# A change to a kernel

A Trainium2 kernel in Tile for eight cores. Each change is traced through the code before it is run; then its result is given, and at the end why.

## The inputs

From the reference program:

~~~python
D_MODEL = 2048
BATCH = 1
SEQ = 512
DEPTH = 1
HG_WIDTH = 1024
HG_HEADS = 8
HG_HEAD_DIM = HG_WIDTH // HG_HEADS
HG_CHUNK = 32
RW_WIDTH = 1024
RW_HEAD_DIM = 64
RW_HEADS = RW_WIDTH // RW_HEAD_DIM
RW_DECAY_LORA = 64
RW_AAA_LORA = 64
RW_MV_LORA = 32
RW_GATE_LORA = 160
RW_SHIFT_WIDTH = 3 * RW_WIDTH + RW_DECAY_LORA + RW_AAA_LORA + RW_GATE_LORA
IN_WIDTH = 4 * HG_WIDTH + RW_SHIFT_WIDTH + 2 * D_MODEL
IN_SPLITS = (HG_WIDTH, 2 * HG_WIDTH, 3 * HG_WIDTH, 4 * HG_WIDTH,
             4 * HG_WIDTH + RW_SHIFT_WIDTH, 4 * HG_WIDTH + RW_SHIFT_WIDTH + D_MODEL)
RW_SPLITS = (RW_WIDTH, 2 * RW_WIDTH, 3 * RW_WIDTH, 3 * RW_WIDTH + RW_DECAY_LORA,
             3 * RW_WIDTH + RW_DECAY_LORA + RW_AAA_LORA)
N_GROUPS = 4
EXPERTS_PER_GROUP = 8
N_EXPERTS = N_GROUPS * EXPERTS_PER_GROUP
TOP_K_IN_GROUP = 2
D_EXPERT = 512
DISPATCH_BLOCK = 128
NORM_EPS = 1e-6
RW_GN_EPS = 64e-5
kernel_name = 'hybrid_hgrn2_rwkv7_hier_moe'
~~~

The reference program's inputs, by name, type and shape, before any split over the cores:

~~~text
x: bfloat16 [1, 512, 2048]
norm_mix_w: bfloat16 [1, 2048]
w_in: bfloat16 [1, 2048, 11552]
hgrn_lb_raw: bfloat16 [1, 1024]
hgrn_onorm_w: bfloat16 [1, 128]
rw_mu: bfloat16 [1, 3360]
rw_w0: bfloat16 [1, 1024]
rw_w_up: bfloat16 [1, 64, 1024]
rw_a0: bfloat16 [1, 1024]
rw_a_up: bfloat16 [1, 64, 1024]
rw_g_up: bfloat16 [1, 160, 1024]
rw_k_k: bfloat16 [1, 1024]
rw_k_a: bfloat16 [1, 1024]
rw_r_k: bfloat16 [1, 16, 64]
rw_ln_w: bfloat16 [1, 1024]
rw_ln_b: bfloat16 [1, 1024]
rw_v0: bfloat16 [0, 1024]
rw_v_down: bfloat16 [0, 1024, 32]
rw_v_up: bfloat16 [0, 32, 1024]
w_branch_hg: bfloat16 [1, 1024, 2048]
w_branch_rw: bfloat16 [1, 1024, 2048]
w_out: bfloat16 [1, 2048, 2048]
norm_ffn_w: bfloat16 [1, 2048]
router_group_w: bfloat16 [1, 2048, 4]
router_group_b: bfloat16 [1, 4]
router_expert_w: bfloat16 [1, 2048, 32]
router_expert_b: bfloat16 [1, 32]
expert_w_gate: bfloat16 [1, 32, 2048, 512]
expert_w_up: bfloat16 [1, 32, 2048, 512]
expert_w_down: bfloat16 [1, 32, 512, 2048]
final_norm_w: bfloat16 [2048]
~~~

## The kernel

This version passes the check below. Parts that the changes do not touch are left out, as marked.

~~~python
from contextlib import ExitStack
import concourse.bass as bass
from concourse import mybir
DT = mybir.dt
F32, F32R, BF16, F16 = DT.float32, DT.float32r, DT.bfloat16, DT.float16
A = mybir.AluOpType
AF = mybir.ActivationFunctionType
AX = mybir.AxisListType
G8 = [list(range(8))]
W0C = 0.6065306597126334
ALL = ("core_a", "core_b", "hbm")
CAP = 64
NT = 512
def input_shard_spec():
    return {
        "rw_w_up": (None, None, ALL),
        "rw_a_up": (None, None, ALL),
        "rw_g_up": (None, None, ALL),
        "rw_w0": (None, ALL),
        "rw_a0": (None, ALL),
        "rw_k_k": (None, ALL),
        "rw_k_a": (None, ALL),
# ... lines 23 to 32 left out
        "expert_w_up": (None, ALL, None, None),
        "expert_w_down": (None, ALL, None, None),
        "final_norm_w": (ALL,),
    }
class Mem:
    G = 128
    def __init__(self, pool, size):
        self.pool, self.n = pool, size // self.G
        self.t = [0] * self.n
        self.clock, self.count = 0, 0
        self.small = 17 * 1024 // self.G
        self.where = {}
    def tile(self, shape, dt, name, top=False):
        size = 1
        for d in shape[1:]:
            size *= d
        nb = -(-size * mybir.dt.size(dt) // self.G)
        best = None
        small = nb * self.G <= 1024
        step = 1 if small else min(max(nb // 16 * 16, 16), 64)
        lo, hi = (0, self.small) if small else (self.small, self.n)
        for i in range(lo, hi - nb + 1, step):
            w = self.t[i:i + nb]
            if None in w:
                continue
            a, b = i, i + nb
            while a > lo and self.t[a - 1] is not None:
                a -= 1
            while b < hi and self.t[b] is not None:
                b += 1
            c = (max(w) > self.clock - 8, b - a - nb if min(i - a, b - i - nb) == 0 else self.n, max(w))
            if best is None or c < best[0]:
                best = (c, i)
        if best is None:
            raise ValueError(f"no room for {name}: {nb * self.G} B; live: " + str(sorted(((k[1], k[0]) for k in self.where.values()), reverse=True)))
        i = best[1]
        self.t[i:i + nb] = [None] * nb
        self.count += 1
        tl = self.pool.tile(shape, dt, name=f"{name}_{self.count}", offset=i * self.G)
        self.where[id(tl)] = (name, nb * self.G, i, nb, tl)
        return tl
    def free(self, *tiles):
        self.clock += 1
        for tl in tiles:
            _, _, i, nb, _ = self.where.pop(id(tl))
            self.t[i:i + nb] = [self.clock] * nb
def _b3(ap, shape):
    return ap.broadcast_to(shape)
class _InOrder:
    def __init__(self, tc, eng, dep):
        self.tc, self.eng, self.dep, self.on, self.last = tc, eng, dep, False, None
    def start(self):
        self.on, self.last = True, None
    def stop(self):
        self.on = False
    def __getattr__(self, name):
        f = getattr(self.eng, name)
        if not callable(f):
            return f
        def call(*a, **k):
            i = f(*a, **k)
            if self.on and hasattr(i, "ins"):
                if self.last is not None:
                    self.tc.add_manual_dep(i.ins, self.last.ins.name, self.dep)
                self.last = i
            return i
        return call
def _build(tc, ins, outs, dbg=None):
    nc = tc.nc
    V, S, P, T, Q = nc.vector, nc.scalar, nc.gpsimd, nc.tensor, nc.sync
    out = outs[0]
    pid = Q.partition_id()
    pidv = V.partition_id()
    nosync = mybir.DependencyInfo(mybir.DependencyClass.NoSync, mybir.DependencyReason.DATA)
    V = _InOrder(tc, V, nosync)
    LUT = (AF.Exp, AF.Ln, AF.Sigmoid, AF.Tanh, AF.Silu)
    lut = {"load": None, "users": []}
    sync = mybir.DependencyInfo(mybir.DependencyClass.Sync, mybir.DependencyReason.DATA)
    def after(inst, earlier):
        tc.add_manual_dep(inst.ins, earlier.ins.name, sync)
    bulk = []
    def load(dst, src):
        d = Q.dma_start(dst, src)
        if len(bulk) >= 3:
            after(d, bulk[-3])
        bulk.append(d)
        return d
    def table(name):
        ld = S.preload_act_table_set(name)
        for u in lut["users"]:
            tc.add_manual_dep(ld.ins, u.ins.name, nosync)
        if lut["load"] is not None and not lut["users"]:
            tc.add_manual_dep(ld.ins, lut["load"].ins.name, nosync)
        lut["load"], lut["users"] = ld, []
    def act(o, i, f, **k):
        a = S.activation(o, i, f, **k)
        if f in LUT:
            tc.add_manual_dep(a.ins, lut["load"].ins.name, nosync)
            lut["users"].append(a)
        return a
    pin = {"on": True, "last": None}
    def pe(i):
        if pin["on"]:
            if pin["last"] is not None:
                tc.add_manual_dep(i.ins, pin["last"].ins.name, nosync)
            pin["last"] = i
        return i
    def mm(o, l, r, start=True, stop=True, **k):
        return pe(T.matmul(o, l, r, start=start, stop=stop, **k))
    def note(name, ap):
        if dbg is not None:
            dbg(nc, name, ap)
    w_in = ins["w_in"][0].rearrange("(k p) c -> p k c", p=128)
    with ExitStack() as st:
        enter = st.enter_context
        mem = Mem(enter(tc.tile_pool(name="mem", bufs=1)), 207 * 1024)
        free = mem.free
        psz = enter(tc.tile_pool(name="psz", bufs=2, space=bass.MemoryType.PSUM))
        psa = enter(tc.tile_pool(name="psa", bufs=4, space=bass.MemoryType.PSUM))
        pss = enter(tc.tile_pool(name="pss", bufs=2, space=bass.MemoryType.PSUM))
        def bank(pool=None, dt=F32):
            return (pool or psa).tile([128, 512], dt, name="bank")
        def f32t(name, dt=F32, shape=None):
            return mem.tile(shape or [128, NT], dt, name=name)
        wnr = mem.tile([32, 128], BF16, name="wnr")
        prow = mem.tile([12, 128], BF16, name="prow")
        P.memset(prow[:], 0.0)
        xt = mem.tile([128, 4, 2048], BF16, name="xt")
# ... lines 161 to 163 left out
        for i in range(4):
            bulk.append((S if i % 2 else Q).dma_start(xt[:, :, i * 512:(i + 1) * 512], xv[:, :, i * 512:(i + 1) * 512]))
        mu = ins["rw_mu"]
        Q.dma_start(prow[0:3, :], mu[0, 0:3072].rearrange("(j c) -> j c", j=3)[:, bass.ds(pid * 128, 128)])
        Q.dma_start(prow[11:12, 0:36], mu[:, bass.ds(pid * 36 + 3072, 36)])
        lup = mem.tile([36, 10, 128], BF16, name="lup")
        P.memset(lup[:, 0:6, :], 0.0)
# ... lines 171 to 177 left out
        def load_z(i):
            name, off, m, stride = z_tiles[i]
            w = mem.tile([128, 16, m], BF16, name="wz")
            load(w[:], w_in[:, :, bass.ds(pid * stride + off, m)])
            if m > 128:
                wtile[name + "0"], wtile[name + "1"] = w[:, :, 0:128], w[:, :, 128:256]
                gates.append(w)
            else:
                wtile[name] = w
        gates = []
        for i in range(6):
            load_z(i)
        table("natural_log_exp_and_others")
        identf = mem.tile([128, 128], F32, name="identf")
        P.memset(identf[:], 0.0)
        P.affine_select(identf[:], identf[:], pattern=[[-1, 128]], compare_op=A.not_equal, fill=1.0, base=0, channel_multiplier=1)
        identb = mem.tile([128, 128], BF16, name="identb")
        P.tensor_copy(identb[:], identf[:])
        ones = mem.tile([128, 128], F32, name="ones")
        V.memset(ones[:], 1.0)
        eps = mem.tile([128, 2], F32, name="eps")
        V.memset(eps[:, 0:1], 1e-6)
        V.memset(eps[:, 1:2], 64e-5)
        wn = mem.tile([128, 2, 16], F32, name="wn")
        cols = mem.tile([128, 12], F32, name="cols")
        for i, src in enumerate((ins["rw_w0"][:, :], ins["rw_a0"][:, :], ins["rw_k_k"][:, :], ins["rw_k_a"][:, :], ins["rw_r_k"][0].rearrange("(o h) d -> o (h d)", o=1),
                                 ins["rw_ln_w"][:, :], ins["rw_ln_b"][:, :], ins["hgrn_onorm_w"][:, :])):
            P.dma_start(prow[3 + i:4 + i, :], src)
        P.dma_start(lup[:, 0, :], ins["rw_w_up"][0, 0:36, :])
        P.dma_start(lup[0:28, 1, :], ins["rw_w_up"][0, 36:64, :])
# ... lines 208 to 212 left out
        warm = mem.tile([128, 512], BF16, name="warm")
# ... lines 214 to 217 left out
        def dummy(n):
            pb = bank()
            for _ in range(n):
                mm(pb[:], warm[:, 0:128], warm[:])
# ... lines 222 to 224 left out
        xT = mem.tile([128, 16, NT], F16, name="xT")
        ssq = mem.tile([128, 4, 4], F32, name="ssq")
        junk = [mem.tile([128, 512], BF16, name="junk") for _ in range(2)]
        vchain = []
        def inorder(i):
            if vchain:
                tc.add_manual_dep(i.ins, vchain[-1].ins.name, nosync)
            vchain.append(i)
        def square(q, i, on_act):
            xq = xt[:, i, q * 512:(q + 1) * 512]
            if on_act:
                act(junk[0][:], xq, AF.Square, accum_out=ssq[:, i, q:q + 1])
            else:
                inorder(V.scalar_tensor_tensor(junk[1][:], xq, 1.0, xq, A.mult, A.mult, accum_out=ssq[:, i, q:q + 1]))
        for q in range(4):
            for k in range(4 * q, 4 * q + 4):
# ... lines 241 to 243 left out
                inorder(V.tensor_scalar(xT[:, k, :], pb[:], wn[:, 0, k:k + 1], None, A.mult))
            for i in range(4 if q < 3 else 1):
                square(q, i, True)
        for i in range(1, 4):
            square(3, i, False)
        ssum = mem.tile([128, 4], F32, name="ssum")
        V.tensor_reduce(ssum[:], ssq[:], AX.X, A.add)
        free(*junk, xt)
        lnv = mem.tile([128, 4], F32, name="lnv")
        act(lnv[:], ssum[:], AF.Ln, scale=1.0 / 2048, bias=eps[:, 0:1])
        rs1 = mem.tile([128, 4], F32, name="rs1")
        act(rs1[:], lnv[:], AF.Exp, scale=-0.5)
        pb = bank(pss, BF16)
        pe(T.transpose(pb[:, 0:12], prow[:], identb[0:12, 0:12]))
        V.tensor_copy(cols[:], pb[:, 0:12])
        free(wnr, prow, ssq, ssum, lnv)
        wlo = wtile["lo"]
        plo = bank(psz)
        for k in range(16):
            mm(plo[0:36, :], wlo[:, k, :], xT[:, k, :], start=(k == 0), stop=(k == 15))
        Rbc = mem.tile([128, NT], F32, name="Rbc")
        def make_rbc():
            pr = bank(pss)
            for i in range(4):
                mm(pr[:, i * 128:(i + 1) * 128], rs1[:, i:i + 1].broadcast_to([128, 128]), identf[:])
            V.tensor_copy(Rbc[:], pr[:])
        MU_R, MU_K, MU_V, W0, A0, KK, KA, RK, LNW, LNB, ON, MU_L = [cols[:, i:i + 1] for i in range(12)]
        omc = mem.tile([128, 12], F32, name="omc")
        P.tensor_scalar(omc[:], cols[:], -1.0, 1.0, A.mult, A.add)
        gi = mem.tile([36, 8], F32, name="gi")
        P.iota(gi[:], pattern=[[36, 8]], base=0, channel_multiplier=1, allow_small_or_imprecise_dtypes=True)
        lk = mem.tile([36, 8], F32, name="lk")
        V.tensor_copy(lk[:, 0:1], gi[:, bass.ds(pidv, 1)])
# ... lines 277 to 283 left out
        identh = mem.tile([128, 128], F16, name="identh")
        P.tensor_copy(identh[:], identf[:])
        onesr = mem.tile([128, 128], F32R, name="onesr")
        P.tensor_copy(onesr[:], ones[:])
        bo = mem.tile([128, 128], F32, name="bo")
# ... lines 289 to 291 left out
        blk1 = mem.tile([128, 128], F32R, name="blk1")
        P.tensor_copy(blk1[:], bo[:])
        cen = mem.tile([128, 128], F32, name="cen")
        P.tensor_scalar(cen[:], bo[:], -1.0 / 64, None, A.mult)
        P.tensor_tensor(cen[:], cen[:], identf[:], A.add)
        tri = mem.tile([128, 128], F32, name="tri")
        mask2 = mem.tile([128, 2, 64], F32, name="mask2")
        maskX = mem.tile([128, 64], F32, name="maskX")
        id2 = mem.tile([128, 64], F32, name="id2")
        id2h = mem.tile([128, 64], F16, name="id2h")
        def halves(dst, src):
            for h in range(2):
                hs = slice(64 * h, 64 * h + 64)
                P.tensor_copy(dst[hs], src[hs, hs])
        P.affine_select(tri[:], ones[:], pattern=[[1, 128]], compare_op=A.is_ge, fill=0.0, base=-1, channel_multiplier=-1)
        halves(mask2[:, 0, :], tri)
        ub = mem.tile([128, 128], BF16, name="ub")
        P.tensor_copy(ub[:], tri[:])
        P.affine_select(tri[:], ones[:], pattern=[[1, 128]], compare_op=A.is_ge, fill=0.0, base=0, channel_multiplier=-1)
        halves(mask2[:, 1, :], tri)
        maskH = mem.tile([128, 128], F32, name="maskH")
        P.tensor_copy(maskH[:], tri[:])
        for j in range(3):
            P.memset(maskH[32 * j:32 * j + 32, 32 * (j + 1):128], 0.0)
        P.affine_select(tri[:], ones[:], pattern=[[-1, 128]], compare_op=A.is_ge, fill=0.0, base=-1, channel_multiplier=1)
        halves(maskX[:], tri)
        halves(id2[:], identf)
        halves(id2h[:], identf)
        ob = mem.tile([128, 128], BF16, name="ob")
        P.tensor_copy(ob[:], ones[:])
        free(tri)
        sga = mem.tile([128, 4, NT], F16, name="sga")
        zt = {}
        def evac(name, pz, m, pad=0, oap=None):
            o = None
            if oap is None:
                o = mem.tile([m, NT + pad], F32, name="z_" + name)
                oap = o[:, pad:]
                if pad:
                    P.memset(o[:, 0:1], 0.0)
            with tc.high_priority():
                V.tensor_tensor(oap, pz[0:m, :], Rbc[0:m, :], A.mult)
            if name[0] != "g":
                free(wtile[name])
            return o
        def proj(name, pad=0):
            m = wtile[name].shape[2]
            pz = bank(psz)
            for k in range(16):
                mm(pz[0:m, :], wtile[name][:, k, :], xT[:, k, :], start=(k == 0), stop=(k == 15))
            return evac(name, pz, m, pad)
        def shift(z, m, muc, omc_, o):
            t = mem.tile([m, NT], F32, name="sh_t")
            act(t[:], z[:, 1:], AF.Copy, scale=omc_)
            V.scalar_tensor_tensor(o, z[:, 0:NT], muc, t[:], A.mult, A.add)
            free(t)
        c3 = lambda ap: ap.rearrange("p (c t) -> p c t", t=64)
        table("sigmoid_and_others")
        with tc.high_priority():
            pzk = bank(psz)
# ... lines 352 to 356 left out
            lv = mem.tile([36, NT], F32, name="lv")
            shift(zl, 36, MU_L[0:36], omc[0:36, 11:12], lv[:])
            lsg = mem.tile([36, NT], F32, name="lsg")
            act(lsg[:], lv[:], AF.Sigmoid, scale=lk[:, 3:4])
            V.tensor_scalar(lsg[:], lsg[:], lk[:, 4:5], lk[:, 5:6], A.mult, A.add)
            lo16 = mem.tile([36, NT], F16, name="lo16")
            V.scalar_tensor_tensor(lo16[:], lv[:], lk[:, 7:8], lsg[:], A.mult, A.add)
            free(zl, lv, lsg)
            L = mem.tile([36, 8, NT], F16, name="L")
            cl = tc.collective(replica_groups=G8, shared_outs=[L[:]], sems=1)
            cc = cl.__enter__()
            inc = cc.remote_dma_broadcast_einops(L[:], lo16[:], remote_sem=cc.sems[0], repeat="R p f -> S p R f")
        zk = evac("k", pzk, 128, 1)
        kv = f32t("kv")
        shift(zk, 128, MU_K, omc[:, 1:2], kv[:])
        sqk = f32t("sqk", F32R)
        act(sqk[:], kv[:], AF.Square, scale=KK)
        free(zk)
        zr = proj("r", 1)
# ... lines 376 to 386 left out
        zf = proj("f")
        cc.wait_inc(cc.sems[0], inc, acquire=[L[:]])
        cl.__exit__(None, None, None)
        anchor = []
        def lora_up(sl):
            p_ = bank()
            for n, (j, r) in enumerate(sl):
                last = mm(p_[:], lup[:, j, :], L[:, r, :], start=(n == 0), stop=(n == len(sl) - 1))
            anchor.append(last)
            return p_
        sgw = f32t("sgw")
        act(sgw[:], lora_up([(0, 0), (1, 1)])[:], AF.Sigmoid, bias=W0)
        av = f32t("av")
        act(av[:], lora_up([(2, 1), (3, 2), (4, 3)])[:], AF.Sigmoid, bias=A0)
        gv = f32t("gv")
        act(gv[:], lora_up([(5, 3), (6, 4), (7, 5), (8, 6), (9, 7)])[:], AF.Copy)
        free(L, lo16, lup)
        note("gv", gv)
        note("av", av)
        note("sgw", sgw)
        table("natural_log_exp_and_others")
        W = [{"g": [], "u": [], "d": []} for _ in range(4)]
        def load_e(e, parts="gud", dep=None, qs=range(4)):
            src = {"g": ins["expert_w_gate"][0, e].rearrange("(k p) f -> p k f", p=128), "u": ins["expert_w_up"][0, e].rearrange("(k p) f -> p k f", p=128)}
            w = W[e]
            for nm in parts.replace("d", ""):
                for q in qs:
                    t = mem.tile([128, 4, 512], BF16, name="we" + nm)
                    d = load(t[:], src[nm][:, 4 * q:4 * q + 4, :])
                    w[nm].append(t)
                    if dep is not None:
                        after(d, dep)
            for q in range(4 if "d" in parts else 0):
                t = mem.tile([128, 2048], BF16, name="wed")
                d = load(t[:], ins["expert_w_down"][0, e, 128 * q:128 * q + 128, :])
                w["d"].append(t)
                if dep is not None:
                    after(d, dep)
        load_z(6)
        load_e(0, "g")
        load_z(7)
        load_z(8)
        load_e(0, "u")
        load_z(9)
        load_e(0, "d")
        Ls = f32t("Ls", shape=[128, NT + 1])
        P.memset(Ls[:, 0:1], 0.0)
        zer = f32t("zer")
        P.memset(zer[:], 0.0)
        V.tensor_tensor_scan(Ls[:, 1:], sgw[:], zer[:], 0.0, A.add, A.add)
        free(sgw, zer)
        L3, Lp3 = c3(Ls[:, 1:]), c3(Ls[:, 0:NT])
        mid = L3[:, :, 31:32]
# ... lines 440 to 442 left out
        E65 = f32t("E65", shape=[128, 8, 65])
        act(E65[:], Lm[:], AF.Exp, scale=-W0C)
        Em = f32t("Em", shape=[128, 8, 64])
        act(Em[:], Lm[:, :, 1:], AF.Exp, scale=W0C)
        rn = f32t("rn")
        act(sc[:], sc[:], AF.Ln)
        act(rn[:], sc[:], AF.Exp, scale=-0.5)
        kk = f32t("kk")
        V.scalar_tensor_tensor(kk[:], kv[:], KK, rn[:], A.mult, A.mult)
# ... lines 452 to 454 left out
        AR = f32t("AR", shape=[128, 8, 2, 64])
# ... lines 456 to 466 left out
        mgl = mem.tile([128, 7], F32, name="mgl")
        V.tensor_tensor(mgl[:].unsqueeze(2), L3[:, 1:8, 31:32], L3[:, 0:7, 31:32], A.subtract)
        mgc = mem.tile([128, 7], F32, name="mgc")
        act(mgc[:], mgl[:], AF.Exp, scale=-W0C)
        free(Ls, Lm, kk, kka, Em, E65)
        zi = proj("i")
        queue = []
        def want(name, **k):
            queue.append({"name": name, "k": 0, "arg": k})
        def fill(n):
            while n > 0 and queue:
                f = queue[0]
                w = wtile[f["name"]]
                if f["k"] == 0:
                    f["pz"] = bank(psz)
                mm(f["pz"][:], w[:, f["k"], :], xT[:, f["k"], :], start=(f["k"] == 0), stop=(f["k"] == 15))
                f["k"] += 1
                n -= 1
                if f["k"] == 16:
                    queue.pop(0)
                    zt[f["name"]] = evac(f["name"], f["pz"], 128, **f["arg"])
# ... lines 488 to 493 left out
        b8 = lambda p_: p_[:].rearrange("p (c t) -> p c t", t=64)
        def each(p_, l, r, cs=range(8), start=True, stop=True):
            for c in cs:
                for hs in H2:
                    mm(p_[hs, c * 64:(c + 1) * 64], l(hs, c), r(hs, c), start=start, stop=stop)
        def tr64(src):
            p_ = bank()
            for c in range(8):
                for hs in H2:
                    pe(T.transpose(p_[hs, c * 64:(c + 1) * 64], src(hs, c), identf[hs, hs]))
            return b8(p_)
        XT = f32t("XT", F16, [128, 8, 64])
        X = f32t("X", F16, [128, 8, 64])
        RbT = f32t("RbT", shape=[128, 8, 64])
        AKR = f32t("AKR", shape=[128, 8, 2, 64])
        RHS = f32t("RHS", shape=[128, 8, 128])
# ... lines 510 to 516 left out
        def g_ar():
            act(RHS[:, :, 0:64], tr64(lambda hs, c: AR[hs, c, 0, :]), AF.Copy)
        def g_vk():
            act(Vk[:], tr64(lambda hs, c: c3(vv[:])[hs, c, :]), AF.Copy)
        def g_bk():
            act(Bk[:], tr64(lambda hs, c: Bt[hs, c, :]), AF.Copy)
        def g_kk():
            act(Kk[:], tr64(lambda hs, c: Kt[hs, c, :]), AF.Copy)
        def g_ak(g):
            pm = bank()
            for c in range(4):
                for hs in H2:
                    mm(pm[hs, c * 128:(c + 1) * 128], Kt[hs, g * 4 + c, :], AR[hs, g * 4 + c, :, :].rearrange("p a t -> p (a t)"))
            V.tensor_tensor(AKR[:, g * 4:g * 4 + 4, :, :], pm[:].rearrange("p (c a t) -> p c a t", c=4, a=2), _b3(mask2[:].unsqueeze(1), [128, 4, 2, 64]), A.mult)
        def g_rb():
            pt = bank()
            each(pt, lambda hs, c: Bt[hs, c, :], lambda hs, c: AR[hs, c, 1, :])
            V.tensor_tensor(RbT[:], b8(pt), _b3(mask2[:, 1:2, :], [128, 8, 64]), A.mult)
        def g_akv():
            pt = bank()
            each(pt, lambda hs, c: AKR[hs, c, 0, :], lambda hs, c: Vk[hs, c, :])
            act(RHS[:, :, 64:128], b8(pt), AF.Copy)
        between = [[g_vk, lambda: fill(3)], [lambda: g_ak(0)], [lambda: fill(5), lambda: g_ak(1)], [g_ar], [g_akv]]
        g_rb()
        TT = f32t("TT", F16, [128, 8, 64])
        V.tensor_tensor(TT[:], XT[:], _b3(id2h[:].unsqueeze(1), [128, 8, 64]), A.add)
        for j in range(5):
# ... lines 544 to 548 left out
            if not last:
# ... lines 550 to 552 left out
                if j % 2:
                    act(XTn[:], b8(p2), AF.Copy)
                else:
                    V.tensor_copy(XTn[:], b8(p2))
            for g in between[j]:
                g()
            p3 = bank()
            each(p3, lambda hs, c: Xn[hs, c, :], lambda hs, c: TT[hs, c, :])
            TTn = f32t("TT", F32 if last else F16, [128, 8, 64])
            V.tensor_tensor(TTn[:], b8(p3), TT[:], A.add)
            free(X, TT)
            if not last:
                free(XT)
                XT = XTn
            X, TT = Xn, TTn
# ... lines 568 to 570 left out
        WU = f32t("WU", shape=[128, 8, 128])
        for g in range(2):
            pm = bank()
            for c in range(4):
                for hs in H2:
                    mm(pm[hs, c * 128:(c + 1) * 128], TT[hs, g * 4 + c, :], RHS[hs, g * 4 + c, :])
            src = pm[:].rearrange("p (c t) -> p c t", t=128)
            if g:
                act(WU[:, 4:8, :], src, AF.Copy)
            else:
                V.tensor_copy(WU[:, 0:4, :], src)
        free(TT, RHS)
        g_kk()
        fill(3)
        MT = f32t("MT", shape=[128, 8, 64])
        PS = f32t("PS", shape=[128, 8, 64])
        Qp = f32t("Qp", shape=[128, 8, 64])
        pn = bank()
        for c in range(7):
            for hs in H2:
                mm(pn[hs, c * 64:(c + 1) * 64], Bk[hs, c, :], WU[hs, c, 64:128], stop=False)
            for hs in H2:
                mm(pn[hs, c * 64:(c + 1) * 64], Kk[hs, c, :], Vk[hs, c, :], start=False)
        V.tensor_tensor(PS[:, 1:8, :], b8(pn)[:, 0:7, :], _b3(mgc[:].unsqueeze(2), [128, 7, 64]), A.mult)
        pm = bank()
# ... lines 596 to 602 left out
        b3 = lambda pm: pm[:].rearrange("p (b t) -> p b t", t=128)
        def trans(src):
            pt = bank()
            for b in range(4):
                pe(T.transpose(pt[:, b * 128:(b + 1) * 128], src[:, b * 128:(b + 1) * 128], identf[:]))
            return b3(pt)
        def sigm(z, o):
            V.tensor_scalar(o, z, -44.0, None, A.max)
            act(o, o, AF.Exp, scale=-1.0)
            act(o, o, AF.Ln, bias=ones[:, 0:1])
            act(o, o, AF.Exp, scale=-1.0)
# ... lines 614 to 655 left out
        def h_v():
            act(hvtok[:], trans(zi), AF.Copy)
        def h_k():
            act(hktok[:], trans(hks), AF.Copy)
        def h_sc():
            psc = bank()
            for b in range(4):
                mm(psc[:, b * 128:(b + 1) * 128], hkt[:, b * 128:(b + 1) * 128], hqt[:, b * 128:(b + 1) * 128])
            V.tensor_tensor(scT[:], b3(psc), _b3(maskH[:].unsqueeze(1), [128, 4, 128]), A.mult)
        def h_ds():
            for j in range(4):
                pd = bank()
                js = slice(j * 32, j * 32 + 32)
                for b in range(4):
                    mm(pd[:, b * 128:(b + 1) * 128], hktok[js, b, :], hvtok[js, b, :])
                nb = 4 if j < 3 else 3
                act(Sh[:].rearrange("p (b j) v -> p b j v", j=4)[:, 0:nb, j + 1, :] if j < 3 else Sh[:, 4:16:4, :], b3(pd)[:, 0:nb, :], AF.Copy)
        def h_hop(c):
            V.scalar_tensor_tensor(Sh[:, c, :], Sh[:, c - 1, :].bitcast(F32), e3[:, (c - 1) * 32 + 31:(c - 1) * 32 + 32], Sh[:, c, :].bitcast(F32), A.mult, A.add)
        pY = bank(pss)
        def y_part(n):
            for c in range(8) if n < 2 else range(1, 8):
                for hs in H2:
                    l, r = ((Vk[hs, c, :], AKR[hs, c, 1, :]), (WU[hs, c, 64:128], RbT[hs, c, :]), (PS[hs, c, :], Qp[hs, c, :]))[n]
                    mm(pY[hs, c * 64:(c + 1) * 64], l, r, start=(n == 0 and c == 0), stop=(n == 2 and c == 7), skip_group_check=True)
        wbh = mem.tile([128, 8, 256], BF16, name="wbh")
        wbr = mem.tile([128, 8, 256], BF16, name="wbr")
        wo = mem.tile([128, 16, 256], BF16, name="wo")
        xo = mem.tile([128, 4, 256], BF16, name="xo")
# ... lines 685 to 697 left out
        Y = f32t("Y")
# ... lines 699 to 712 left out
        Yh = mem.tile([128, 8, NT], F16, name="Yh")
        Yw = mem.tile([128, 8, NT], F16, name="Yw")
        GA = "R p f -> S p R f"
        c1 = ExitStack()
        cc = c1.enter_context(tc.collective(replica_groups=G8, shared_outs=[Yh[:], Yw[:]], sems=2))
        nsem = [0]
        def send(cc, dst, src, pat=GA):
            s = cc.sems[nsem[0]]
            nsem[0] += 1
            inc = cc.remote_dma_broadcast_einops(dst, src, remote_sem=s, **pat if isinstance(pat, dict) else {"repeat": pat})
            return lambda: cc.wait_inc(s, inc, acquire=[dst])
        load_e(1, "u")
        pc_ = bank()
# ... lines 726 to 737 left out
        yr = mem.tile([128, NT], F16, name="yr")
# ... lines 739 to 759 left out
        O = f32t("O")
# ... lines 761 to 766 left out
        yh = mem.tile([128, NT], F16, name="yh")
# ... lines 768 to 772 left out
        rwb = mem.tile([128, 2, 36], BF16, name="rwb")
        wfo = mem.tile([128, 2], BF16, name="wfo")
        rbb = mem.tile([128, 36], BF16, name="rbb")
        fwr = mem.tile([128, 256], BF16, name="fwr")
# ... lines 777 to 782 left out
        rwf = mem.tile([128, 2, 36], F32, name="rwf")
        wff = mem.tile([128, 2], F32, name="wff")
        rbf = mem.tile([128, 36], F32, name="rbf")
        fwb = mem.tile([128, 256], F32, name="fwb")
# ... lines 787 to 791 left out
        iot4 = mem.tile([128, CAP, 4], F16, name="iot4")
        P.iota(iot4[:], pattern=[[1, CAP], [0, 4]], base=0, channel_multiplier=0, allow_small_or_imprecise_dtypes=True)
        tw = mem.tile([128, 4, 4, 2], F16, name="tw")
        P.iota(tw[:], pattern=[[128, 4], [0, 8]], base=0, channel_multiplier=1, allow_small_or_imprecise_dtypes=True)
        iot = mem.tile([128, CAP], F32, name="iot")
# ... lines 797 to 804 left out
        PAY = 2 * 336
# ... lines 806 to 808 left out
        Mg = [mem.tile([128, 8, NT], F16, name=f"Mg{i}") for i in range(2)]
# ... lines 810 to 813 left out
        mgs = [mem.tile([128, 2, 256], F16, name=f"mgs{i}") for i in range(2)]
        tabs = [mem.tile([128, 2, 256], F32, name="tab") for _ in range(2)]
# ... lines 816 to 829 left out
        Hall = [mem.tile([128, 8, 512], BF16, name=f"Hall{i}") for i in range(2)]
        Sall = [mem.tile([128, 8, 80], F32, name=f"Sall{i}") for i in range(2)]
        hown = mem.tile([128, 4, 256], F32, name="hown")
        hbf = mem.tile([128, 4, 256], BF16, name="hbf")
        stt_ = mem.tile([128, 4, 40], F32, name="stt_")
# ... lines 835 to 843 left out
        hTs = [mem.tile([128, 2, 128], F32, name="hT") for _ in range(4)]
        jk = mem.tile([128, 256], F32, name="jk")
        def w_out(t, beside={}):
            hh, o = t // 2, (t % 2) * 128
            ph = bank()
            for r in range(8):
                for m in range(2):
                    if r * 2 + m in beside:
                        beside[r * 2 + m]()
                    f = mm(ph[:, 0:256], Mg[hh][:, r, m * 256 + o:m * 256 + o + 128], wo[:, r * 2 + m, :], start=(r + m == 0), stop=(r == 7 and m == 1))
            V.tensor_tensor(hown[:, t, :], ph[:, 0:256], xo[:, t, :], A.add)
            act(hbf[:, t, :], hown[:, t, :], AF.Copy)
            act(jk[:], hown[:, t, :], AF.Square, accum_out=stt_[:, t, 36:37])
            return f
        def h_t(t):
            pt = bank(pss)
            for c in range(2):
                f = pe(T.transpose(pt[:, c * 128:(c + 1) * 128], hown[:, t, c * 128:(c + 1) * 128], identf[:]))
            V.tensor_copy(hTs[t][:], pt[:, 0:256].rearrange("p (c t) -> p c t", c=2))
            return f
        def logits(t):
            pl = bank(pss)
            for c in range(2):
                mm(pl[:, 0:36], hTs[t][:, c, :], rwf[:, c, :], start=(c == 0), stop=(c == 1))
            return V.tensor_copy(stt_[:, t, 0:36], pl[:, 0:36])
        def send_s(hh):
            ws.append(send(cc, Sall[hh][:], stt_[:, 2 * hh:2 * hh + 2, :].rearrange("p t e -> p (t e)")))
        def send_h(hh):
            wh.append(send(cc, Hall[hh][:], hbf[:, 2 * hh:2 * hh + 2, :].rearrange("p t c -> p (t c)")))
        def rt(n, s, dt=F32):
            return mem.tile(s, dt, name=n)
# ... lines 875 to 887 left out
        def route(hh):
            h, h4 = slice(2 * hh, 2 * hh + 2), slice(8 * hh, 8 * hh + 8)
            two = (2 * hh, 2 * hh + 1)
            def sums():
                Sv = Sall[hh][:].rearrange("p r (t e) -> p t e r", t=2)
                V.tensor_reduce(st_[:, h, 36:37], Sv[:, :, 36:37, :], AX.X, A.add)
                act(rs2[:, h].unsqueeze(2), st_[:, h, 36:37], AF.Ln, scale=1.0 / 2048, bias=eps[:, 0:1])
                act(rs2[:, h], rs2[:, h], AF.Exp, scale=-0.5)
                V.tensor_reduce(st_[:, h, 0:36], Sv[:, :, 0:36, :], AX.X, A.add)
                P.tensor_copy(rs2e[:, h], _b3(rs2[:, h].unsqueeze(2), [128, 2, 4]))
            def scaled():
                for t in two:
                    V.scalar_tensor_tensor(lg[:, t, :], st_[:, t, 0:36], rs2[:, t:t + 1], rbf[:], A.mult, A.add)
            def groups():
                V.tensor_reduce(gm[:, h], lg[:, h, 0:4], AX.X, A.max)
                for t in two:
                    V.tensor_scalar(gneg[:, t, :], lg[:, t, 0:4], gm[:, t], -1e30, A.is_lt, A.mult)
            def tops():
                V.tensor_tensor(em[:, h4, :].rearrange("p (t g) e -> p t g e", t=2), lg[:, h, 4:36].rearrange("p t (g e) -> p t g e", e=8), gneg[:, h].unsqueeze(3).broadcast_to([128, 2, 4, 8]), A.add)
                for t in two:
                    V.max(mx[:, t, :], em4[:, t, :])
                V.tensor_tensor(Mo[:, h], em4[:, h, bass.ds(pidv * 4, 4)], _b3(m2[:, h], [128, 2, 4]), A.is_ge)
            return sums, scaled, groups, tops
        def slots(hh):
            h4 = slice(8 * hh, 8 * hh + 8)
            pp = bank(psz)
            for t in (2 * hh, 2 * hh + 1):
                for t2 in range(t + 1):
                    mm(pp[:, t * 4:(t + 1) * 4], ub[:] if t2 == t else ob[:], Mo[:, t2, :], start=(t2 == 0), stop=(t2 == t))
            V.tensor_scalar(pos[:, h4], Mo[:].rearrange("p t e -> p (t e)")[:, h4], -4096.0, 4096.0, A.mult, A.add)
            V.tensor_tensor(posh[:, h4], pp[:, h4], pos[:, h4], A.add)
# ... lines 919 to 923 left out
        def gather(t, ks):
            for k in ks:
                c0 = (t % 2) * 256 + (k % 2) * 128
                mm(pxs[k // 2][:, (k % 2) * 256:(k % 2) * 256 + 256], Hall[t // 2][:, k // 2, c0:c0 + 128], Pm[:, t].rearrange("p s e -> p (s e)"), start=(t == 0 and k % 2 == 0), stop=(t == 3 and k % 2 == 1), skip_group_check=True)
        NS = 4 * CAP
        first = w_out(0)
        load_e(2, "g", dep=first, qs=(2,))
        w_out(1, {8: lambda: h_t(0)})
        send_h(0)
        w_out(2, {5: lambda: h_t(1), 9: lambda: logits(0), 11: lambda: logits(1), 12: lambda: send_s(0)})
        Pm = mem.tile([128, 4, CAP, 4], F16, name="Pm")
        P0 = mem.tile([128, 4, CAP, 4], F16, name="P0")
        xs = mem.tile([128, 16, NS], BF16, name="xs")
        r0, r1 = route(0), route(1)
        def at5():
            d = h_t(2)
            load_e(2, "g", dep=d, qs=(3,))
            load_e(2, "u", dep=d, qs=(0,))
        def at13():
            V.start()
            ws[0]()
            r0[0]()
# ... lines 946 to 954 left out
        free(jk, *hTs)
        note("hown", hown)
        dummy(4)
        slots(0)
        load_e(2, "u", dep=anc, qs=(1, 2, 3))
        load_e(2, "d", dep=anc, qs=range(4))
        dummy(4)
        wh[0]()
# ... lines 963 to 978 left out
        for k in range(0, 16, 2):
            gather(2, (k, k + 1))
            gather(3, (k, k + 1))
            for j in (k, k + 1):
                xs4 = xs[:, j, :].rearrange("p (e s) -> p e s", e=4)
                px4 = pxs[j // 2][:, (j % 2) * 256:(j % 2) * 256 + 256].rearrange("p (s e) -> p e s", e=4)
                if j % 2:
                    V.tensor_scalar(xs4, px4, wn[:, 1, j:j + 1], None, A.mult)
                else:
                    act(xs4, px4, AF.Copy, scale=wn[:, 1, j:j + 1])
        gd = rt("gd", [128, 4, 4])
        V.tensor_tensor(gd[:], lg[:, :, 0:4], _b3(gm[:], [128, 4, 4]), A.subtract)
        ge = rt("ge", [128, 4, 4])
        act(ge[:], gd[:], AF.Exp)
        emo = rt("emo", [128, 4, 4])
        V.tensor_copy(emo[:], em4[:, :, bass.ds(pidv * 4, 4)])
        gsum = rt("gsum", [128, 4, 1])
        V.tensor_reduce(gsum[:], ge[:], AX.X, A.add)
        pgr = rt("pgr", [128, 4, 1])
        V.reciprocal(pgr[:], gsum[:])
        d21 = rt("d21", [128, 4, 1])
        V.tensor_tensor(d21[:], m2, m1, A.subtract)
        act(d21[:], d21[:], AF.Exp)
        den = rt("den", [128, 4, 1])
        V.tensor_scalar(den[:], d21[:], 1.0, None, A.add)
# ... lines 1004 to 1016 left out
        P.tensor_copy(tw[:, :, :, 1], Wo[:])
        table("silu_and_others")
        iw = mem.tile([128, 8], F32, name="iw")
        P.memset(iw[:], 0.0)
# ... lines 1021 to 1024 left out
        Mall = mem.tile([128, 4, 32], BF16, name="Mall")
# ... lines 1026 to 1030 left out
        cmax = mem.tile([1, 1], F32, name="cmax")
        V.tensor_reduce(cmax[:], pcn[0:1, 0:32], AX.X, A.max)
        cint = mem.tile([1, 1], DT.int32, name="cint")
        V.tensor_copy(cint[:], cmax[:])
        free(Pm, posh, rs2e, *Hall)
        load_e(3, "g")
        wys = []
        def spread(i):
            for r in range(8):
                V.tensor_scalar(PwA[i][:, r, :], itk[:], IW[:, r, 2 * i:2 * i + 1], IW[:, r, 2 * i + 1:2 * i + 2], A.is_equal, A.mult)
        def combine(pr_, part=range(32)):
            for i in part:
                t, r = i // 8, i % 8
                mm(pc[t][:, 0:256], PwA[pr_][:, r, t * 128:t * 128 + 128], YS[pr_][:, r, :], start=(pr_ == 0 and r == 0), stop=(pr_ == 1 and r == 7))
        late = None
        for pr_ in range(2):
            ats = []
            for e in (2 * pr_, 2 * pr_ + 1):
# ... lines 1049 to 1058 left out
                        mm(pgu[:, 256 + f * CAP:256 + (f + 1) * CAP], W[e]["u"][k // 4][:, k % 4, f * 128:(f + 1) * 128], xs[:, k, es], start=(k == 0), stop=(k == 15))
                sl = mem.tile([128, 256], F32, name="sl")
                act(sl[:], pgu[:, 0:256], AF.Silu)
                at = mem.tile([128, 4, CAP], BF16, name="at")
                V.tensor_tensor(at[:].rearrange("p f s -> p (f s)"), sl[:], pgu[:, 256:512], A.mult)
                ats.append(at)
                free(sl, *W[e]["g"], *W[e]["u"])
                if e == 0:
                    load_e(3, "u")
                    itk = mem.tile([128, NT], F16, name="itk")
                    P.iota(itk[:], pattern=[[1, NT]], base=0, channel_multiplier=0, allow_small_or_imprecise_dtypes=True)
                    IW = mem.tile([128, 8, 8], F32, name="IW")
                    YS = [mem.tile([128, 8, 256], BF16, name=f"YS{i}") for i in range(2)]
                    c2 = ExitStack()
                    cc = c2.enter_context(tc.collective(replica_groups=G8, shared_outs=[t[:] for t in (IW, *YS)], sems=4))
                    nsem[0] = 0
                    wiw = send(cc, IW[:], iw[:])
                elif e == 1:
                    load_e(3, "d")
            ys = mem.tile([128, 2048], BF16, name="ys")
            ysT = mem.tile([128, 4, 512], BF16, name="ysT")
            def evac(n, o, i):
                if n % 2:
                    V.tensor_copy(o, i)
                else:
                    act(o, i, AF.Copy)
            def down(ns):
                pds = {n: bank() for n in ns}
                for j in range(2):
                    for n in ns:
                        for b in range(4):
                            for f in range(4):
                                mm(pds[n][:, b * 128 + j * 64:b * 128 + j * 64 + 64], W[2 * pr_ + j]["d"][f][:, n * 512 + b * 128:n * 512 + b * 128 + 128], ats[j][:, f, :], start=(f == 0), stop=(f == 3))
                for n in ns:
                    evac(n, ysT[:, n, :], pds[n][:])
            def turn(n):
                pt = bank(dt=BF16)
                for b in range(4):
                    pe(T.transpose(pt[:, b * 128:(b + 1) * 128], ysT[:, n, b * 128:(b + 1) * 128], identb[:]))
                evac(n + 1, ys[:, n * 512:(n + 1) * 512], pt[:])
            def finish_down(pr_=pr_):
                turn(3)
                free(ysT)
                wys.append(send(cc, YS[pr_][:], ys[:].rearrange("p (s c) -> p s c", s=8), {"rearrange": "R p S f -> S p R f"}))
            down((0, 1))
            turn(0)
            down((2,))
            turn(1)
            down((3,))
            free(*W[2 * pr_]["d"], *W[2 * pr_ + 1]["d"], *ats)
            turn(2)
            if pr_ == 0:
                late = finish_down
                PwA = [mem.tile([128, 8, NT], F16, name=f"PwA{i}") for i in range(2)]
                wiw()
                for i in range(2):
                    spread(i)
            else:
                wys[0]()
                pc = [bank(pss), bank(pss), bank(psz), bank(psz)]
                combine(0, range(8))
                finish_down()
        combine(0, range(8, 32))
        wys[1]()
        c2.close()
        nmax = nc.values_load(cint[0:1, 0:1], min_val=0, max_val=NT)
        combine(1)
        acc = mem.tile([128, 4, 256], F32, name="acc")
        ov = out[0].rearrange("(t p) d -> p t d", p=128)
        def finale(first):
            table("natural_log_exp_and_others")
            ob_ = mem.tile([128, 4, 256], BF16, name="ob_")
            fst = mem.tile([128, 4, 8], F32, name="fst")
            V.memset(fst[:], 0.0)
            jk2 = mem.tile([128, 256], F32, name="jk2")
            Fs = [mem.tile([128, 8, 8], F32, name=f"Fs{i}") for i in range(4)]
            Of = [mem.tile([128, 8, 256], BF16, name=f"Of{i}") for i in range(4)]
            ots = []
            nsem[0] = 0
            with tc.collective(replica_groups=G8, shared_outs=[t[:] for t in (*Fs, *Of)], sems=8) as cx:
                wf = []
                for t in range(4):
                    if first:
                        V.tensor_tensor(acc[:, t, :], pc[t][:, 0:256], hown[:, t, :], A.add)
                    act(jk2[:], acc[:, t, :], AF.Square, accum_out=fst[:, t, 0:1])
                    V.tensor_tensor(ob_[:, t, :], acc[:, t, :], fwb[:], A.mult)
                    wf.append((send(cx, Fs[t][:], fst[:, t, :]), send(cx, Of[t][:], ob_[:, t, :])))
                for t in range(4):
                    wf[t][0]()
                    rs3 = mem.tile([128, 1], F32, name="rs3")
                    V.tensor_reduce(rs3[:], Fs[t][:, :, 0], AX.X, A.add)
                    act(rs3[:], rs3[:], AF.Ln, scale=1.0 / 2048, bias=eps[:, 0:1])
                    act(rs3[:], rs3[:], AF.Exp, scale=-0.5)
                    wf[t][1]()
                    ot = mem.tile([128, 2048], BF16, name="ot")
                    V.tensor_scalar(ot[:], Of[t][:].rearrange("p r c -> p (r c)"), rs3[:], None, A.mult)
                    (Q if t % 2 else S).dma_start(ov[:, t, :], ot[:])
                    ots += [rs3, ot]
            free(ob_, fst, jk2, *Fs, *Of, *ots)
        finale(True)
        def fresh():
            pin["last"] = None
            lut["load"], lut["users"] = None, []
            bulk.clear()
        def extra_range():
            V.tensor_scalar(pos[:], pos[:], float(CAP), None, A.subtract)
            table("silu_and_others")
            Pm = mem.tile([128, 4, 4, CAP], F16, name="Pm")
            Pw = mem.tile([128, 4, 4, CAP], F16, name="Pw")
            for t in range(4):
                for e in range(4):
                    c = slice(t * 4 + e, t * 4 + e + 1)
                    V.tensor_scalar(Pm[:, t, e, :], iot[:], pos[:, c], rs2[:, t:t + 1], A.is_equal, A.mult)
                    V.tensor_scalar(Pw[:, t, e, :], iot[:], pos[:, c], Wo[:, t, e:e + 1], A.is_equal, A.mult)
            xs = mem.tile([128, 16, NS], BF16, name="xs")
            for k in range(16):
                px = bank()
                for t in range(4):
# ... lines 1177 to 1179 left out
            PwT = mem.tile([128, 2, NT], F16, name="PwT")
# ... lines 1181 to 1185 left out
            ys = mem.tile([128, 2, 2048], BF16, name="ys")
            for pr_ in range(2):
                ats = []
                for e in (2 * pr_, 2 * pr_ + 1):
                    W[e] = {"g": [], "u": [], "d": []}
                    load_e(e)
                    pgu = bank(psz)
                    for o, nm in ((0, "g"), (256, "u")):
# ... lines 1194 to 1196 left out
                    sl = mem.tile([128, 256], F32, name="sl")
                    act(sl[:], pgu[:, 0:256], AF.Silu)
                    at = mem.tile([128, 4, CAP], BF16, name="at")
# ... lines 1200 to 1209 left out
            PwB = [mem.tile([128, 8, NT], F16, name=f"PwB{i}") for i in range(2)]
            YB = [mem.tile([128, 8, 256], BF16, name=f"YB{i}") for i in range(2)]
            nsem[0] = 0
            with tc.collective(replica_groups=G8, shared_outs=[t[:] for t in (*PwB, *YB)], sems=4) as cx:
                ws = [send(cx, PwB[i][:], PwT[:, i, :]) for i in range(2)]
                ws += [send(cx, YB[i][:], ys[:, i, :].rearrange("p (s c) -> p s c", s=8), {"rearrange": "R p S f -> S p R f"}) for i in range(2)]
                for w in ws:
                    w()
            for t in range(4):
                px = bank()
                for i in range(2):
                    for r in range(8):
                        mm(px[:, 0:256], PwB[i][:, r, t * 128:t * 128 + 128], YB[i][:, r, :], start=(i + r == 0), stop=(i == 1 and r == 7))
                V.tensor_tensor(acc[:, t, :], px[:, 0:256], acc[:, t, :], A.add)
            free(Pm, Pw, xs, PwT, ys, *PwB, *YB)
        with tc.If(nmax > CAP):
            fresh()
            hb2 = mem.tile([128, 4, 256], BF16, name="hb2")
            V.tensor_copy(hb2[:], hown[:])
            Hx = [mem.tile([128, 8, 512], BF16, name=f"Hx{i}") for i in range(2)]
            nsem[0] = 0
            with tc.collective(replica_groups=G8, shared_outs=[t[:] for t in Hx], sems=2) as cx:
                for w in [send(cx, Hx[hh][:], hb2[:, 2 * hh:2 * hh + 2, :].rearrange("p t c -> p (t c)")) for hh in range(2)]:
                    w()
            with tc.For_i(0, NT // CAP - 1, 1):
                fresh()
                extra_range()
            free(hb2, *Hx)
            finale(False)
def kernel(tc, ins, outs):
    _build(tc, ins, outs)
~~~

## The check

Each version is built for the chip and then run in the instruction-level simulator with its race detector on. The run must end, and the outputs must be finite and agree with the reference within bounds. A version can fail by a data race, a semaphore race, a deadlock, NaN or inf, wrong values, a read of memory that it has not written, or a refusal by the build. The simulator fills memory that was never written with NaN and refuses most reads of bytes that still belong to an earlier tile. Tile gives a tile its slot at its first write; tiles of one tag take their slots in the order in which the code first writes them, while other ready work may be reordered; a deadlock over slots is found when the kernel is built. The race detector takes semaphore waits and drains, with what follows from them, as order. Queue order serves between TensorE's matmuls and transposes, except in the row-tile case below; on another engine it does not order a compute instruction's write after an earlier compute instruction's read, whatever the distance. It also counts as data races, when nothing orders them, two engines on one PSUM bank and 32-partition quadrant, reads included; two matmuls from different row tiles of one tiling mode into one bank and quadrant; and two Pool instructions in which different Q7 cores both read or both write the same 16 partitions, the cores being counted from each operand's start partition. A wait on an engine's compute instruction covers its earlier compute instructions. Most reads of SBUF or PSUM bytes last written under another tensor's name are refused, padding included.

## Change 1, to the kernel above

~~~diff
--- before.py
+++ after.py
@@ -1,5 +1,7 @@
 from contextlib import ExitStack
 import concourse.bass as bass
+from concourse.kernels.custom_comms.operand import get_peer_info
+from concourse.libnrt import ArmIdentity
 from concourse import mybir
 DT = mybir.dt
 F32, F32R, BF16, F16 = DT.float32, DT.float32r, DT.bfloat16, DT.float16
@@ -111,10 +113,10 @@
     def after(inst, earlier):
         tc.add_manual_dep(inst.ins, earlier.ins.name, sync)
     bulk = []
-    def load(dst, src):
+    def load(dst, src, ahead=3):
         d = Q.dma_start(dst, src)
-        if len(bulk) >= 3:
-            after(d, bulk[-3])
+        if len(bulk) >= ahead:
+            after(d, bulk[-ahead])
         bulk.append(d)
         return d
     def table(name):
@@ -406,7 +408,7 @@
         note("sgw", sgw)
         table("natural_log_exp_and_others")
         W = [{"g": [], "u": [], "d": []} for _ in range(4)]
-        def load_e(e, parts="gud", dep=None, qs=range(4)):
+        def load_e(e, parts="gud", dep=None, qs=range(4), ahead=3):
             src = {"g": ins["expert_w_gate"][0, e].rearrange("(k p) f -> p k f", p=128), "u": ins["expert_w_up"][0, e].rearrange("(k p) f -> p k f", p=128)}
             w = W[e]
             for nm in parts.replace("d", ""):
@@ -418,7 +420,7 @@
                         after(d, dep)
             for q in range(4 if "d" in parts else 0):
                 t = mem.tile([128, 2048], BF16, name="wed")
-                d = load(t[:], ins["expert_w_down"][0, e, 128 * q:128 * q + 128, :])
+                d = load(t[:], ins["expert_w_down"][0, e, 128 * q:128 * q + 128, :], ahead)
                 w["d"].append(t)
                 if dep is not None:
                     after(d, dep)
@@ -1074,7 +1076,7 @@
                     nsem[0] = 0
                     wiw = send(cc, IW[:], iw[:])
                 elif e == 1:
-                    load_e(3, "d")
+                    load_e(3, "d", ahead=6)
             ys = mem.tile([128, 2048], BF16, name="ys")
             ysT = mem.tile([128, 4, 512], BF16, name="ysT")
             def evac(n, o, i):
@@ -1114,6 +1116,9 @@
                 for i in range(2):
                     spread(i)
             else:
+                Og = [mem.tile([128, 8, 258], BF16, name=f"Og{t}") for t in range(4)]
+                for t in range(4):
+                    P.memset(Og[t][:], 0.0)
                 wys[0]()
                 pc = [bank(pss), bank(pss), bank(psz), bank(psz)]
                 combine(0, range(8))
@@ -1125,7 +1130,16 @@
         combine(1)
         acc = mem.tile([128, 4, 256], F32, name="acc")
         ov = out[0].rearrange("(t p) d -> p t d", p=128)
-        def finale(first):
+        def scaled_out(t, ssq, o):
+            rs3 = mem.tile([128, 1], F32, name="rs3")
+            V.tensor_reduce(rs3[:], ssq, AX.X, A.add)
+            act(rs3[:], rs3[:], AF.Ln, scale=1.0 / 2048, bias=eps[:, 0:1])
+            act(rs3[:], rs3[:], AF.Exp, scale=-0.5)
+            ot = mem.tile([128, 8, 256], BF16, name="ot")
+            V.tensor_scalar(ot[:], o, rs3[:], None, A.mult)
+            (Q if t % 2 else S).dma_start(ov[:, t, :], ot[:].rearrange("p r c -> p (r c)"))
+            return rs3, ot
+        def finale():
             table("natural_log_exp_and_others")
             ob_ = mem.tile([128, 4, 256], BF16, name="ob_")
             fst = mem.tile([128, 4, 8], F32, name="fst")
@@ -1138,24 +1152,40 @@
             with tc.collective(replica_groups=G8, shared_outs=[t[:] for t in (*Fs, *Of)], sems=8) as cx:
                 wf = []
                 for t in range(4):
-                    if first:
-                        V.tensor_tensor(acc[:, t, :], pc[t][:, 0:256], hown[:, t, :], A.add)
                     act(jk2[:], acc[:, t, :], AF.Square, accum_out=fst[:, t, 0:1])
                     V.tensor_tensor(ob_[:, t, :], acc[:, t, :], fwb[:], A.mult)
                     wf.append((send(cx, Fs[t][:], fst[:, t, :]), send(cx, Of[t][:], ob_[:, t, :])))
                 for t in range(4):
                     wf[t][0]()
-                    rs3 = mem.tile([128, 1], F32, name="rs3")
-                    V.tensor_reduce(rs3[:], Fs[t][:, :, 0], AX.X, A.add)
-                    act(rs3[:], rs3[:], AF.Ln, scale=1.0 / 2048, bias=eps[:, 0:1])
-                    act(rs3[:], rs3[:], AF.Exp, scale=-0.5)
                     wf[t][1]()
-                    ot = mem.tile([128, 2048], BF16, name="ot")
-                    V.tensor_scalar(ot[:], Of[t][:].rearrange("p r c -> p (r c)"), rs3[:], None, A.mult)
-                    (Q if t % 2 else S).dma_start(ov[:, t, :], ot[:])
-                    ots += [rs3, ot]
+                    ots += scaled_out(t, Fs[t][:, :, 0], Of[t][:])
             free(ob_, fst, jk2, *Fs, *Of, *ots)
-        finale(True)
+        table("natural_log_exp_and_others")
+        jk2 = mem.tile([128, 256], F32, name="jk2")
+        og = mem.tile([128, 4, 258], BF16, name="og")
+        cpus = {}
+        for k in range(128):
+            one = ArmIdentity(k, n=128)
+            cpus[one.logical] = one.pa
+        ots = []
+        with tc.collective(replica_groups=G8, shared_outs=[t[:] for t in Og], sems=4) as cx:
+            for t in range(4):
+                V.tensor_tensor(acc[:, t, :], pc[t][:, 0:256], hown[:, t, :], A.add)
+                act(jk2[:], acc[:, t, :], AF.Square, accum_out=og[:, t, 256:258].bitcast(F32))
+                V.tensor_tensor(og[:, t, 0:256], acc[:, t, :], fwb[:], A.mult)
+            for arm in tc.SwitchCoreId([mybir.EngineType.Pool], n=128):
+                rank = arm.logical % 8
+                base = arm.logical - rank
+                to = get_peer_info(arm.pa, cpus[base])
+                total = sum(get_peer_info(cpus[base + r], cpus[base]).peer_dma_mask.bit_count() for r in range(8))
+                for t in range(4):
+                    cx.remote_dma(Og[t][:, rank, :], og[:, t, :], remote_sem=cx.sems[t], pid=to.peer_pid, routing_id=to.peer_routing_id, dma_engine_mask=to.peer_dma_mask)
+                if rank == 0:
+                    for t in range(4):
+                        cx.wait_inc(cx.sems[t], total, acquire=[Og[t][:]])
+            for t in range(4):
+                ots += scaled_out(t, Og[t][:, :, 256:258].bitcast(F32)[:, :, 0], Og[t][:, :, 0:256])
+        free(jk2, og, *Og, *ots)
         def fresh():
             pin["last"] = None
             lut["load"], lut["users"] = None, []
@@ -1235,6 +1265,6 @@
                 fresh()
                 extra_range()
             free(hb2, *Hx)
-            finale(False)
+            finale()
 def kernel(tc, ins, outs):
     _build(tc, ins, outs)
~~~

### Trace

1. Hunks in order.
   - Two imports are added: `get_peer_info` and `ArmIdentity`.
   - `load` gains `ahead=3`, and the sync edge becomes `bulk[-ahead]`.
   - `load_e` gains `ahead`, passed only to the "d" loads.
   - `load_e(3, "d", ahead=6)` touches four [128, 2048] BF16 tiles.
   - In the `pr_ == 1` branch, four `Og` tiles [128, 8, 258] BF16 are allocated and zeroed by Pool.
   - `scaled_out(t, ssq, o)` is factored out, and `ot` becomes [128, 8, 256].
   - `finale` loses `first` and the `acc` addition.
   - The first finale becomes inline code with `og` [128, 4, 258], a collective with 4 semaphores, a 128-arm switch on Pool, `remote_dma` to the base core, and a wait on rank 0 only.
   - The call in the If becomes `finale()`.

2. `load` and `ahead`. For the default, `bulk[-3]` is unchanged. With `ahead=6`, the first load waits on the sixth bulk load back, and the next three follow the same rule. `bulk` already holds many entries from `load_z` and `load_e`, so index -6 exists. Is any slot protected only by the old edge? Each `wed` tile is a `mem.tile` at a fixed offset in one pool, and its first write depends on the releases of the tiles that held those bytes. The edge only limits how many loads are in flight. Later `load` calls occur in `extra_range`, after `bulk.clear()`. This hunk keeps the data order.

3. Space for `Og`. One tile is 8 * 258 * 2 = 4128 B per partition, padded to 33 units of 128 B (4224 B). Four take 16896 B. An earlier line has run `free(*W[2 * pr_]["d"], *W[2 * pr_ + 1]["d"], *ats)`, which returns eight 4096 B tiles of experts 2 and 3, and all gate and up tiles were freed in the expert loop. At 33 units, `step` is max(33 // 16 * 16, 16) = 32. A hole of a few adjacent freed tiles suffices, and the freed gate and up tiles are [128, 4, 512] BF16 at 4096 B each, in dozens. The room is ample.

4. Does the Pool memset of `Og` block something that its own predecessor needs? The freed bytes were last read by the expert matmuls, at the latest `down((3,))`, which precede `turn(2)` and `combine(0, range(8))` in the pinned TensorE order. The memset waits for matmuls that wait on neither the memset nor `wys[0]`. No cycle follows. Each memset covers all 258 columns of all 8 rows, so every byte that is later read under the name `Og` has been written under it.

5. `og` writes. For t = 0, `act(..., accum_out=og[:, t, 256:258].bitcast(F32))` writes bytes 512 to 515. For t = 1 the start is 516 + 512 = 1028, for t = 3 it is 1548 + 512 = 2060, and each is a multiple of 4, which the Trainium skill's page on SBUF (State Buffer) requires of an fp32 operand. `V.tensor_tensor(og[:, t, 0:256], ...)` writes 512 disjoint bytes. All 258 columns are therefore written before the send. `acc[:, t, :]` is written from `pc[t]` and `hown` first, as the old `first` branch did. `pc` is read by VectorE once `combine(1)` is complete, with dependencies tracked by tile.

6. Reads. `Og[t][:, :, 256:258].bitcast(F32)[:, :, 0]` is [128, 8] with a row step of 516 B, or 129 fp32 elements, a whole number. The start, 512, is aligned. The reduction gives [128, 1], as the old `Fs[t][:, :, 0]` did. `Og[t][:, :, 0:256]` is [128, 8, 256] BF16 and matches `ot`. The output DMA flattens a contiguous `ot`, so column r * 256 + c is rank r's column c, the same mapping as before.

7. The table. `table("natural_log_exp_and_others")` is called before the Ln and Exp. In the If, `fresh()` resets `lut` and `finale()` calls `table` again. `Square` is outside `LUT`, and it was used next to several tables before. `finale()` in the If no longer needs `first`: its `acc` was written inline and updated in `extra_range`. Nothing still passes an argument.

8. The switch, on core 0: `arm.logical` 0, rank 0, base 0, and `to` is core 0 itself. It issues four DMAs, one per t, into `Og[t][:, 0, :]`, then waits for `total` on each of four semaphores. On core 3: rank 3, base 0, so it sends to `Og[t][:, 3, :]` on core 0 and does not wait. On core 7: row 7. The eight senders fill rows 0 to 7 of each `Og[t]`, 258 columns each, and no two share a row. Core 127 gives rank 7, base 120, which is consistent but not exercised by eight cores.

9. Is the count right? `total` sums `peer_dma_mask.bit_count()` over r = 0..7, computed by the same function that supplies each sender's `dma_engine_mask`. Sender r's mask has n_r bits and `total` is the sum of n_r. If each engine of the mask raises the semaphore by one, the wait is met exactly when all eight have landed. The Trainium skill's DMA page (DMA: Bandwidth & Descriptors) says each participating engine's last descriptor posts a +1 after that engine's data. How `remote_dma` builds its increments is not printed, so agreement is likely but not shown. Each t has its own semaphore in this collective, so the increments of another t cannot satisfy that wait.

10. Can a peer's write land before rank 0's memset? `Og` is named in `shared_outs`, as every earlier destination was, and the collective is entered after the memsets in the code. Its ready signals depend on the local accesses of those tiles, so a sender goes only after rank 0's zeroing. On rank 0 the readers follow `wait_inc(..., acquire=[Og[t][:]])`. On ranks 1 to 7 no remote write arrives, so their reads meet only their own memset.

11. Values on ranks 1 to 7. `Og` is zero there, so the sum is 0, Ln(0 / 2048 + 1e-6) is about -13.8, Exp(6.9) is about 1000, and 1000 * 0 = 0. Their `out` after the inline code is finite but all zero, where the old kernel gave the full result on every core. Unless the If is taken, only the base core holds the answer. The printed check does not say whose `out` is compared. The zeroing and the single destination fit a check that takes the first core's output, but the lines do not settle it. If all eight outputs were compared and the If were not taken, the result would be F.

12. The packed sum. The DMA carries the fp32 sum as two BF16 words. The low word can look like a BF16 NaN: its eight exponent bits are all ones in about 1 of 256 cases, or about 16 of 512 * 8 values. Is it ever computed on as BF16? The only compute reads take 256:258 through `bitcast(F32)` and 0:256 as BF16. A copy without a cast moves bytes, so no value changes. A finiteness check of DMA data by its declared dtype would trip here, but nothing printed shows one.

13. Lifetime of `og`. `free(jk2, og, *Og, *ots)` only marks the bytes. The next tile on them, such as `hb2` in the If, depends on the releases of `og`, which include the sending DMAs. `jk2` is rewritten by ScalarE alone and its content is never read.

14. Weighing. Order, space, alignment and addressing hold in the printed lines. The riskiest new access is rank 0's read of `Og[t]`, closed by `cx.wait_inc(cx.sems[t], total, acquire=[Og[t][:]])` together with `shared_outs`. What remains open is the zero output on seven cores (F), the packed word under a strict finiteness check (E), and the increment count of `remote_dma` (D). None is established by the code, so the forecast leans to a pass with limited confidence.

Verdict before the run: it passes the check (chance of passing: 60 in 100).

### Result

The version produced NaN or inf.

~~~text
concourse.bass_interp.WorkerFailure: Worker process crashed during simulation: 5 (exit code 1), 8 (exit code 1)
Worker 5 raised bass_rust.NonfiniteError: og_281_3022 has 1 nan elements, 0.0030281007751937986%
(The other workers' errors are in this exception's `raised`, and on stderr.)
~~~

## Trying a fix

Step 12 found it: `og` is declared BF16 while columns 256:258 hold the fp32 sum, whose low word can be a BF16 NaN. Worker 5's one NaN is 1 of 128 * 258 = 33024, one `og[:, t, :]`. The payload needs a dtype finite throughout.

~~~diff
--- before.py
+++ after.py
@@ -1117,5 +1117,5 @@
                     spread(i)
             else:
-                Og = [mem.tile([128, 8, 258], BF16, name=f"Og{t}") for t in range(4)]
+                Og = [mem.tile([128, 8, 129], F32, name=f"Og{t}") for t in range(4)]
                 for t in range(4):
                     P.memset(Og[t][:], 0.0)
@@ -1163,5 +1163,5 @@
         table("natural_log_exp_and_others")
         jk2 = mem.tile([128, 256], F32, name="jk2")
-        og = mem.tile([128, 4, 258], BF16, name="og")
+        og = mem.tile([128, 4, 129], F32, name="og")
         cpus = {}
         for k in range(128):
@@ -1172,6 +1172,6 @@
             for t in range(4):
                 V.tensor_tensor(acc[:, t, :], pc[t][:, 0:256], hown[:, t, :], A.add)
-                act(jk2[:], acc[:, t, :], AF.Square, accum_out=og[:, t, 256:258].bitcast(F32))
-                V.tensor_tensor(og[:, t, 0:256], acc[:, t, :], fwb[:], A.mult)
+                act(jk2[:], acc[:, t, :], AF.Square, accum_out=og[:, t, 128:129])
+                V.tensor_tensor(og[:, t, 0:128].bitcast(BF16), acc[:, t, :], fwb[:], A.mult)
             for arm in tc.SwitchCoreId([mybir.EngineType.Pool], n=128):
                 rank = arm.logical % 8
@@ -1185,5 +1185,5 @@
                         cx.wait_inc(cx.sems[t], total, acquire=[Og[t][:]])
             for t in range(4):
-                ots += scaled_out(t, Og[t][:, :, 256:258].bitcast(F32)[:, :, 0], Og[t][:, :, 0:256])
+                ots += scaled_out(t, Og[t][:, :, 128], Og[t][:, :, 0:128].bitcast(BF16))
         free(jk2, og, *Og, *ots)
         def fresh():
~~~

As F32, the sum is one finite element, and a pair of finite BF16 values takes its fp32 exponent from the upper one, so it is finite too. Byte layout and space stay: 129 * 4 = 258 * 2. The new risk is the narrowing `bitcast(BF16)` of a strided slice. The old fault may also have hidden a wrong count behind `total`, or a comparison of the zero outputs on ranks 1 to 7; these weigh more than the view. Chance of passing: 77 in 100.

The patched version was refused by the build.

~~~text
(Matmult: I-731)Source Kernel "test_kernel:timed_kernel"File "kernel.py",line 505 [INTERNAL_ERROR] [NCC_IBIR151] PSUM partition on transpose matrix multiplication outputs must be 0, got partition 64 instead! - Please open a support ticket at https:/issues/new. You may also be able to obtain more information using the 'XLA_IR_DEBUG' and 'XLA_HLO_DEBUG' environment variables.
~~~

### A second try, on top of the first

The run shows no NaN message and names no line of the first patch; whether that patch suffices is not settled by a build refusal. NCC_IBIR151 names I-731 at line 505: the transpose output must start at PSUM partition 0, got 64. Counting the two added imports, line 505 is the `T.transpose` in `tr64`, whose output is `p_[hs, ...]`; the second `hs` starts at 64. The change did not write that line, and no printed line shows why the base version's build took it. A repair can keep the halves on their partitions without a transpose-mode instruction. `each` already writes `p_[hs, ...]` by plain matmul, so `mm` with the data as `lhsT` and `identf[hs, hs]` as the moving operand gives the same transpose. The other printed transposes start at partition 0.

~~~diff
--- before.py
+++ after.py
@@ -503,5 +503,5 @@
             for c in range(8):
                 for hs in H2:
-                    pe(T.transpose(p_[hs, c * 64:(c + 1) * 64], src(hs, c), identf[hs, hs]))
+                    mm(p_[hs, c * 64:(c + 1) * 64], src(hs, c), identf[hs, hs])
             return b8(p_)
         XT = f32t("XT", F16, [128, 8, 64])
~~~

A plain matmul may write partitions 64 to 127, as `each` does, and each half keeps its own row tile and quadrants, so no new collision follows. Multiplying finite fp32 values by an identity keeps them. The risk is a further refusal: a left-out transpose at partition 64, or another rule behind this one, since the reason for the new refusal is not in print. The increment count and the zero outputs on ranks 1 to 7 also remain open. Chance of passing: 52 in 100.

The patched version passed the check.

The pass confirms both patches together; the `tr64` hunk was tested only on top of the F32 carrier, and neither ran on a chip. The carrier sends the same bytes, so it only quiets the NaN check. The `tr64` hunk gives up transpose mode for the same values. That "the second `hs` starts at 64" rests on the left-out definition of `H2`; the message's partition 64 supports it.

## Why change 1 failed

The message and the pass with the F32 carrier fit one rule: an operand is tested for NaN in the dtype of its access pattern, here the tile's BF16. Of the low half's 65536 patterns, 254 read as a BF16 NaN, so about two such words are expected among a core's 512 sums. Likely the tested read is the source of `cx.remote_dma(Og[t][:, rank, :], og[:, t, :], ...)`; the message names only the tile, but its percentage fits one NaN in the 33024 elements of one such source. Before the change `fst` and `Fs` carried the sums as F32 and `ob_` and `Of` the values as BF16, each in its own dtype.

The refusal's message words a second rule: a transpose's PSUM output must start at partition 0. A plain matmul is outside the rule as the message words it. Yet the base version passed with the same `tr64` line, so what brought the refusal on in the first try is not established, and the change is not shown to have caused it.

On a chip only the checker objects: the copy has one dtype at both ends, and the sum is computed on only through an fp32 view.

The trace in hindsight. Step 12 is where it went wrong. It found the low word, its rate and even the check that would object, then closed on "nothing printed shows one". That is a close on the absence of a rule. The printed check asks for finite outputs and then lists "NaN or inf" as a failure of its own, without limiting it to the outputs. Step 12's own rate, about 16 of 4096 with infinities counted, made a hit on some core nearly certain, yet step 14 listed it beside mere possibilities.

Step 8's account of who waits is also off. Here the `wait_inc` in rank 0's arm declares a count for `Og[t]` and holds nothing there. The reads of `Og` after the switch wait on every core for the largest count over the arms, and the join pads the other arms up to it. Step 10 leaves that count out for ranks 1 to 7; step 11's zero values there stand. The doubts about `total` and the single destination concern lines that are unchanged in the patched version, which met the check; they did not cause this failure.

The refusal over `tr64` concerns a line that the change leaves alone and that passed in the base version, so tracing the diff gave no reason to expect it.

To carry over. When a change packs fp32 values into a BF16 tile, check every operand that covers those bytes in the tile's own dtype, a DMA source included: arbitrary low halves can read as NaN to the simulator. Declaring the carrier F32 and viewing the BF16 part by bitcast avoids it while the BF16 values are finite.
